# A change to a kernel

A Trainium2 kernel in Tile. Each change is traced through the code before it is run; then its result is given, and at the end why.

## The reference

~~~python
import numpy as np
def setup_inputs():
    batch, m, k, n = 16, 512, 1024, 768
    return {
        "x": np.random.randn(batch, m, k).astype(np.float32),
        "weight": np.random.randn(k, n).astype(np.float32),
        "bias": np.random.randn(n).astype(np.float32),
        "residual": np.random.randn(batch, m, n).astype(np.float32),
    }
def reference(x: np.ndarray, weight: np.ndarray, bias: np.ndarray,
              residual: np.ndarray) -> np.ndarray:
    return (np.matmul(x, weight) + bias + residual).astype(np.float32)
import numpy as _np_drawn
_drawn = setup_inputs
def setup_inputs():
    _np_drawn.random.seed(127224572)
    return _drawn()
~~~

## The kernel

This version passes the check below.

~~~python
from contextlib import ExitStack
import concourse.bass as bass
import concourse.tile as tile
from concourse import mybir
from concourse._compat import with_exitstack
FP32 = mybir.dt.float32
BF16 = mybir.dt.bfloat16
U32 = mybir.dt.uint32
P = 128
Q = 32
G = 8
B = 4
ORDER = ("x0a w0 bias w1 x0b r0 x1a x1b r1 x2 r2 x3 r3 x4 st0 st1 "
         "r4 x5 r5 st2 x6a x6b r6 x7a x7b r7 st3 st4+ st6 st7a st7b st7c").split()
PARTS = {"": (0, 8), "a": (0, 4), "b": (4, 8)}
LAST_PARTS = {"a": (0, 4), "b": (4, 6), "c": (6, 8)}
@with_exitstack
def kernel_body(
    ctx: ExitStack,
    tc: tile.TileContext,
    x: bass.AP,
    weight: bass.AP,
    bias: bass.AP,
    residual: bass.AP,
    out: bass.AP,
):
    nc = tc.nc
    stored = ctx.enter_context(nc.semaphore("st"))
    late = 16 * sum(name[:2] == "st" and int(name[2]) > 2 for name in ORDER)
    nc.scalar.sem_inc(stored, late)
    with tc.tile_critical(name="all", no_gpsimd_drain=True):
        emit(nc, ctx, x, weight, bias, residual, out, stored, late)
    nc.sync.wait_ge(stored, late)
def emit(nc, es, x, weight, bias, residual, out, stored, late):
    x2d = x.flatten_outer_dims()
    res2d = residual.flatten_outer_dims()
    out2d = out.flatten_outer_dims()
    M, K = x2d.shape
    N = weight.shape[1]
    R = K // P
    KH = K // 2
    n_sub = M // P
    n_grp = n_sub // G
    n_bat = n_sub // B
    chunks = [(0, 512), (512, N - 512)]
    sp, act, dve, pool, pe = nc.sync, nc.scalar, nc.vector, nc.gpsimd, nc.tensor
    def sbuf(name, shape, dtype):
        return es.enter_context(nc.sbuf_tensor(name, shape, dtype))
    R_SLOT, X_SLOT = G * N, G * K
    X1, X0 = 4 * R_SLOT, 4 * R_SLOT + X_SLOT
    data = sbuf("data", [P, X0 + X_SLOT], FP32)
    w_sb = sbuf("w_sb", [P, R, N], BF16)
    bias_rows = sbuf("bias_rows", [P, N], FP32)
    bias_bc = sbuf("bias_bc", [P, N], FP32)
    xb = sbuf("xb", [P, 2, B, R // 2, 2 * Q, 2], BF16)
    warm = sbuf("warm", [P, 1], FP32)
    tq = sbuf("tq", [P, B, R // 2, 2, Q], U32)
    xt = sbuf("xt", [P, 2, B, R // 2, P], U32)
    po = es.enter_context(nc.psum_tensor("po", [P, 4, 1024], FP32))
    sems = {"st": stored}
    def sem(name):
        if name not in sems:
            sems[name] = es.enter_context(nc.semaphore(name))
        return sems[name]
    def wait(eng, name, value):
        eng.wait_ge(sem(name), value)
    class Rising:
        def __init__(self, eng, name, first, step):
            self.eng, self.name, self.step = eng, name, step
            self.reg = eng.alloc_register(f"r_{name}")
            eng.reg_mov(self.reg, first)
        def wait(self):
            self.eng.wait_ge(sem(self.name), self.reg)
            self.eng.reg_add(self.reg, self.reg, self.step)
    EV0, TM0 = 2, 1
    def group(ap, g):
        return ap[g * G * P:(g + 1) * G * P, :].rearrange("(p j) k -> p j k", p=P)
    def span(start, size):
        return data[:, start:start + size] if isinstance(start, int) else data[:, bass.ds(start, size)]
    def x_rows(g, j, n):
        return span(X0 - (g % 2) * X_SLOT + j * K, n * K).rearrange("p (t k) -> p t k", k=K)
    def r_home(g):
        return (g % 4) * R_SLOT + ((g + 1) // n_grp) * (X0 - 3 * R_SLOT)
    def r_rows(start, j, n):
        return span(start + j * N, n * N).rearrange("p (j n) -> p j n", n=N)
    w_stage = span(3 * R_SLOT, R * N).rearrange("p (r n) -> p r n", n=N)
    w_rows = weight.rearrange("(p r) n -> p r n", p=P)
    def xb_words(c):
        return xb[:, c].rearrange("p t j a r -> p (t j a r)").bitcast(U32).rearrange(
            "p (t j q a) -> p t j q a", t=B, j=R // 2, q=2)
    def cast_x(g, half, c):
        part = x_rows(g, half * B, B)[:, :, c * KH:(c + 1) * KH]
        act.copy(out=xb[:, c],
                 in_=part.rearrange("p t (a j r) -> p t j a r", j=R // 2, r=2)).then_inc(sem("cast"), 1)
    def move_blocks(half, q):
        for m in range(P // Q):
            act.copy(out=xt[q * Q:(q + 1) * Q, half, :, :, m * Q:(m + 1) * Q],
                     in_=tq[m * Q:(m + 1) * Q, :, :, q]).then_inc(sem("mv"), 1)
    act.sem_inc(stored, -late)
    act.copy(out=warm[:], in_=nc.const_aps.tensor(0.0, [P, 1], FP32))
    xa, xo = Rising(act, "xa", 16, 16), Rising(act, "xb", 16, 16)
    tm, tqs = Rising(act, "tm", 1, 1), Rising(act, "tq", 1, 1)
    with act.Fori(0, n_grp) as g:
        for half, loaded in ((0, xa), (1, xo)):
            loaded.wait()
            cast_x(g, half, 0)
            tm.wait()
            cast_x(g, half, 1)
            tqs.wait()
            for q in (0, 1):
                move_blocks(half, q)
    def transpose_blocks():
        dve.transpose(out=tq[:], in_=xb_words(0)).then_inc(sem("tq"), 1)
    def transpose_and_move(half):
        for q in (2, 3):
            words = xb_words(1)[:, :, :, q % 2]
            for m in range(P // Q):
                ins = dve.transpose(out=xt[q * Q:(q + 1) * Q, half, :, :, m * Q:(m + 1) * Q],
                                    in_=words[m * Q:(m + 1) * Q])
        ins.then_inc(sem("tm"), 1)
    def evacuate(home, j, n):
        rt = r_rows(home, j, n)
        dve.tensor_add(out=rt, in0=po[:, j % 4:j % 4 + n, :N], in1=rt).then_inc(sem("ev"), 1)
    dve.memset(bias_rows[:], 0.0).then_inc(sem("ev"), EV0)
    dve.sem_inc(sem("tm"), TM0)
    wait(dve, "bias", 16)
    dve.stream_shuffle(out=bias_bc[:], in_=bias_rows[:], mask=[0] * 32).then_inc(sem("bb"), 1)
    cast, pt, res = Rising(dve, "cast", 1, 1), Rising(dve, "pt", 2, 2), Rising(dve, "r", 16, 16)
    with dve.Fori(0, n_grp) as g:
        for half in (0, 1):
            cast.wait()
            transpose_blocks()
            cast.wait()
            transpose_and_move(half)
            if half == 0:
                with dve.If(g > 0):
                    home = r_home(g - 1)
                    for j in (4, 6):
                        pt.wait()
                        evacuate(home, j, 2)
            else:
                res.wait()
                home = r_home(g)
                for j in (0, 2):
                    pt.wait()
                    evacuate(home, j, 2)
    last = r_home(n_grp - 1)
    wait(dve, "pt", n_sub - 2)
    evacuate(last, 4, 2)
    wait(dve, "add", 29)
    for j in (6, 7):
        wait(dve, "pt", n_sub - G + 1 + j)
        evacuate(last, j, 1)
    ev_end = EV0 + n_sub // 2 + 1
    for h in (0, 1):
        part = slice(h * (R // 2), (h + 1) * (R // 2))
        wait(pool, f"w{h}", 16)
        pool.tensor_copy(out=w_sb[:, part, :], in_=w_stage[:, part, :]).then_inc(sem("wc"), 1)
    wait(pool, "bb", 1)
    def add_bias(t):
        rt = r_rows(r_home(t // G), t % G, 2)
        pool.tensor_add(out=rt, in0=rt,
                        in1=bias_bc[:, None, :].to_broadcast((P, 2, N))).then_inc(sem("add"), 1)
    adds = 0
    added = {}
    for t in range(0, n_sub - 2, 2):
        wait(pool, "ev", EV0 + t // 2 + 1)
        add_bias(t)
        adds += 1
        added[t + 1] = adds
        if t == n_sub - G - 2:
            wait(pool, "r", 16 * n_grp)
            add_bias(n_sub - 2)
            adds += 1
            assert adds == 29
    landed = {}
    def load_into(name):
        before = landed.get(name, 0)
        landed[name] = before + 16
        if before:
            wait(sp, name, before)
        return name
    for name in ORDER:
        into = name
        if name == "bias":
            wait(sp, "ev", EV0)
            src, dst = bias[None, :].to_broadcast((P // Q, N)), bias_rows[0:P:Q, :]
        elif name[0] == "w":
            k0 = int(name[1]) * (R // 2)
            src, dst = w_rows[:, k0:k0 + R // 2, :], w_stage[:, k0:k0 + R // 2, :]
        elif name[0] == "x":
            g, part = int(name[1]), name[2:]
            j0, j1 = PARTS[part]
            if g > 1 and part != "b":
                wait(sp, "cast", 2 * (2 * g - 2))
            if g == 3:
                wait(sp, "wc", 2)
                whole = 16 * sum(n[0] == "x" and len(n) == 2 for n in ORDER)
                sp.sem_inc(sem("xb"), whole)
                landed["xb"] += whole
            into = load_into("xb" if part == "b" else "xa")
            src, dst = group(x2d, g)[:, j0:j1, :], x_rows(g, j0, j1 - j0)
        elif name[0] == "r":
            g = int(name[1])
            if g == n_grp - 1:
                wait(sp, "cast", 2 * (2 * g))
            elif g > 3:
                wait(sp, f"st{g - 4}", 16)
            into = load_into("r")
            src, dst = group(res2d, g), r_rows(r_home(g), 0, G)
        else:
            g, part = int(name[2]), name[3:]
            n = 2 if part == "+" else 1
            j0, j1 = (LAST_PARTS if g == n_grp - 1 else PARTS)[part.strip("+")]
            end = (g + n - 1) * G + j1
            if end == n_sub:
                wait(sp, "ev", ev_end)
            else:
                wait(sp, "add", added[end - 1])
            src, dst = r_rows(r_home(g), j0, j1 - j0), group(out2d, g)[:, j0:j1, :]
            if n > 1:
                src = span(r_home(g), n * R_SLOT).rearrange("p (g k) -> p g k", g=n)
                dst = out2d[g * G * P:(g + n) * G * P, :].rearrange(
                    "(g p j) n -> p g (j n)", g=n, p=P)
            if g > 2:
                into = "st"
        sp.dma_start(out=dst, in_=src).then_inc(sem(into), 16)
    wait(pe, "wc", 2)
    mv, tm, ev = Rising(pe, "mv", 8, 8), Rising(pe, "tm", TM0 + 1, 1), Rising(pe, "ev", 1, 1)
    with pe.Fori(0, n_bat) as b:
        mv.wait()
        tm.wait()
        for i in range(B):
            if i % 2 == 0:
                ev.wait()
            words = xt[:, bass.ds(b % 2, 1), i].rearrange("p o j m -> p (o j) m").bitcast(
                BF16).rearrange("p j (m r) -> p j r m", r=2)
            for k in range(R):
                lhsT = words[:, k // 2, k % 2, :]
                for c, (n0, nl) in enumerate(chunks):
                    dst, rhs = po[:, i, n0:n0 + nl], w_sb[:, k, n0:n0 + nl]
                    if c == 0:
                        ins = pe.matmul(dst, lhsT=lhsT, rhs=rhs, start=(k == 0), stop=(k == R - 1))
                    else:
                        ins = pe.add_instruction(mybir.InstMatmult(
                            name=nc.get_next_instruction_name(),
                            ins=[pe.lower_ap(rhs), pe.lower_ap(lhsT, for_matmul_weights=True)],
                            outs=[pe.lower_ap(dst)],
                            start_tensor_calc=(k == 0),
                            stop_tensor_calc=(k == R - 1),
                            tile_size=(P, P), tile_position=(0, 0), ldweights=False))
            ins.then_inc(sem("pt"), 1)
_INS = ['x', 'weight', 'bias', 'residual']
_OUTS = [((16, 512, 768), 'float32')]
def kernel(**inputs):
    import numpy as _np
    import concourse.bacc as _bacc
    import concourse.tile as _tile
    from concourse import mybir as _mybir
    from concourse.bass_utils import run_bass_kernel_spmd as _run
    nc = _bacc.Bacc("TRN2", target_bir_lowering=False, num_devices=1)
    arrays, args = {}, []
    for name in _INS:
        a = _np.ascontiguousarray(inputs[name])
        if a.dtype.kind in "iu":
            a = a.astype(_np.int64)
        arrays[f"in_{name}_dram"] = a
        args.append(nc.dram_tensor(f"in_{name}_dram", a.shape, _mybir.dt.from_np(a.dtype), kind="ExternalInput").ap())
    for i, (shape, dtype) in enumerate(_OUTS):
        dt = _mybir.dt.from_np(_np.dtype(dtype))
        args.append(nc.dram_tensor(f"out_{i}_dram", shape, dt, kind="ExternalOutput").ap())
    with _tile.TileContext(nc) as tc:
        kernel_body(tc, *args)
    r = _run(nc, [arrays], core_ids=[0])
    got = tuple(r.results[0][f"out_{i}_dram"] for i in range(len(_OUTS)))
    return got[0]
~~~

## The check

Each version is built for the chip and then run in the instruction-level simulator with its race detector on. The run must end, and the outputs must be finite and agree with the reference within bounds. A version can fail by a data race, a semaphore race, a deadlock, NaN or inf, wrong values, a read of memory that it has not written, or a refusal by the build. The simulator fills memory that was never written with NaN and refuses most reads of bytes that still belong to an earlier tile. Tile gives a tile its slot at its first write; tiles of one tag take their slots in the order in which the code first writes them, while other ready work may be reordered; a deadlock over slots is found when the kernel is built.

## Change 1, to the kernel above

~~~diff
--- before.py
+++ after.py
@@ -10,7 +10,7 @@
 Q = 32
 G = 8
 B = 4
-ORDER = ("x0a w0 bias w1 x0b r0 x1a x1b r1 x2 r2 x3 r3 x4 st0 st1 "
+ORDER = ("x0a w0 bias w1 x0b r0 x1a x1b r1 x2 r2 x3 r3 x4 st0+ "
          "r4 x5 r5 st2 x6a x6b r6 x7a x7b r7 st3 st4+ st6 st7a st7b st7c").split()
 PARTS = {"": (0, 8), "a": (0, 4), "b": (4, 8)}
 LAST_PARTS = {"a": (0, 4), "b": (4, 6), "c": (6, 8)}
@@ -74,7 +74,7 @@
             self.eng.reg_add(self.reg, self.reg, self.step)
     EV0, TM0 = 2, 1
     def group(ap, g):
-        return ap[g * G * P:(g + 1) * G * P, :].rearrange("(p j) k -> p j k", p=P)
+        return ap.rearrange("(p g j) k -> p g j k", p=P, j=G)[:, g]
     def span(start, size):
         return data[:, start:start + size] if isinstance(start, int) else data[:, bass.ds(start, size)]
     def x_rows(g, j, n):
@@ -205,7 +205,7 @@
             if g == n_grp - 1:
                 wait(sp, "cast", 2 * (2 * g))
             elif g > 3:
-                wait(sp, f"st{g - 4}", 16)
+                wait(sp, f"st{max(g - 4, 0) // 2 * 2}", 16)
             into = load_into("r")
             src, dst = group(res2d, g), r_rows(r_home(g), 0, G)
         else:
@@ -220,8 +220,7 @@
             src, dst = r_rows(r_home(g), j0, j1 - j0), group(out2d, g)[:, j0:j1, :]
             if n > 1:
                 src = span(r_home(g), n * R_SLOT).rearrange("p (g k) -> p g k", g=n)
-                dst = out2d[g * G * P:(g + n) * G * P, :].rearrange(
-                    "(g p j) n -> p g (j n)", g=n, p=P)
+                dst = out2d.rearrange("(p g j) n -> p g (j n)", p=P, j=G)[:, g:g + n]
             if g > 2:
                 into = "st"
         sp.dma_start(out=dst, in_=src).then_inc(sem(into), 16)
~~~

### Trace

1. The hunks, in order.
- `ORDER`: "st0 st1" becomes "st0+", one store of groups 0 and 1. Touches semaphores `st0`, `st1`, `add`, and the counts `late` and `whole`.
- `group`: group g, partition p, row j maps to DRAM row p·64 + g·8 + j instead of g·1024 + p·8 + j. Touches the x loads, residual loads and single stores.
- The wait before a residual load for g = 4, 5, 6: the name becomes `st{max(g - 4, 0) // 2 * 2}`.
- `dst` of the "+" stores: the new row mapping, sliced `[:, g:g + n]`.

2. Sizes. M = 8192, K = 1024, N = 768, n_sub = 64, n_grp = 8. R_SLOT = 6144 and X_SLOT = 8192 fp32, X1 = 24576, X0 = 32768. `r_home` gives 0, 6144, 12288, 18432 for g = 0..3, then 0, 6144, 12288 for g = 4..6, and 18432 + 14336 = 32768 for g = 7. No allocation changes.

3. `group` shapes. "(p g j) k" with p = 128, j = 8 leaves g = 8192/1024 = 8. `[:, g]` gives [128, 8, K] or [128, 8, N], the shape `[:, j0:j1, :]` expects. For g = 0, partition 1 holds rows 64..71; for g = 3, partition 5 holds rows 344..351; for g = 7, partition 127 holds rows 8184..8191. Every row is named once. Each partition's j rows remain one contiguous run, so the descriptor counts stay small.

4. Do x, residual and out agree? All three pass through `group(x2d, g)`, `group(res2d, g)`, `group(out2d, g)`. The product is row by row: the on-chip path takes x at (partition p, row j) to `po` partition p, added to `r_rows` at (p, j). That path works on SBUF positions only. `w_rows` and the bias do not use `group`. Row p·64 + g·8 + j of x meets the same row of residual and is stored to the same row of out.

5. The merged `dst`. "(p g j) n -> p g (j n)" gives [128, 8, 6144]; j and n are adjacent in DRAM, so the merge is legal. For "st0+": `src = span(0, 12288)` as [128, 2, 6144], covering homes 0 and 6144; `dst` is `[:, 0:2]`, rows p·64 + 0..15. For "st4+": home 0 again, `[:, 4:6]`, rows p·64 + 32..47. This matches `group`. The stores cover g = 0,1 / 2 / 3 / 4,5 / 6 / 7 in parts 0:4, 4:6, 6:8, with no overlap in out.

6. Parsing "st0+". `name[2]` = "0", `part` = "+", n = 2, `PARTS[""]` = (0, 8), `end` = 16, so `wait(sp, "add", added[15])`. The pool loop sets `added[t + 1]` at t = 14, the eighth add: value 8. Adds 1..8 cover tiles 0..15, each behind `wait(pool, "ev", EV0 + t // 2 + 1)`. Both groups are finished before the store reads them.

7. Which semaphore does it raise? `into = name` is "st0+", and `if g > 2: into = "st"` does not fire for g = 0. The DMA therefore ends in `then_inc(sem("st0+"), 16)`. "st4+" avoided this name because g = 4 redirects it to "st".

8. The waits. g = 4: 0 // 2 · 2 = 0, "st0". g = 5: 1 // 2 · 2 = 0, "st0". g = 6: 2 // 2 · 2 = 2, "st2", raised by the entry "st2". g = 7 takes the `cast` branch. Does anything raise "st0"? `sems` is keyed by the exact string, and `sem` allocates a fresh semaphore for an unknown name. `ORDER` no longer holds "st0", and no `sem_inc` names it. So `wait(sp, "st0", 16)` before "r4" is on a semaphore with no increment anywhere.

9. Can the run reach that wait cleanly? "st0+" needs `add` ≥ 8, hence `ev` ≥ 10: the evacuation of group 1 rows 6, 7, done by dve in trip g = 2, half 0, which needs x2 and r1, both issued earlier in `ORDER`. The preceding x4 waits for `cast` ≥ 12, reached from x0..x2. The store issues, and sp stops at "r4".

10. What follows. r4, x5 and all later entries are never issued. `r` stays at 64; dve in trip g = 4, half 1, does `res.wait()` for 80 and stops. act stops for lack of x5, pe for `mv` or `ev`, pool for `ev`.

11. Counts. `late` counts names with `int(name[2]) > 2`: st3, st4+, st6, st7a, st7b, st7c, 96 as before. `whole` counts x2..x5, 64, untouched. `assert adds == 29` does not depend on `ORDER`.

12. Weighing. The row remapping is consistent across loads and stores, and the accesses before "r4" keep their waits, so no race or wrong value is met earlier. The name mismatch, increment on "st0+" against wait on "st0", holds on every schedule. The forecast is a hang at the wait before the load of r4.

Verdict before the run: it deadlocks (chance of passing: 2 in 100).

### Result

The version deadlocked.

~~~text
DeadlockException: Deadlock detected!
simulate(): machine quiescent with 17 timeline(s) still parked — deadlock:
  core 0 I-152: parked on SemWait { wait: SyncWait { sync_type: semaphore, id: 111, ant_name: Some("r"), wait_mode: sem_ge_reg, wait_value: None, wait_reg: Some("DVE_r_r") }, receive_overhead_ns: 11 }
  core 0 I-206: parked on SemWait { wait: SyncWait { sync_type: semaphore, id: 107, ant_name: Some("ev"), wait_mode: sem_ge_imm, wait_value: Some(19), wait_reg: None }, receive_overhead_ns: 35 }
  core 0 I-268: parked on SemWait { wait: SyncWait { sync_type: semaphore, id: 117, ant_name: Some("st0"), wait_mode: sem_ge_imm, wait_value: Some(16), wait_reg: None }, receive_overhead_ns: 0 }
[cut]
~~~

## Trying a fix

Step 8 found it: I-268 is the wait on `st0` for 16 before "r4", while "st0+" raises `st0+`. I-152 (`r`) and I-206 (`ev`, 19) starve behind it. The store must raise the awaited name; stripping "+" in `into` mends this for any merged store.

~~~diff
--- before.py
+++ after.py
@@ -182,5 +182,5 @@
         return name
     for name in ORDER:
-        into = name
+        into = name.strip("+")
         if name == "bias":
             wait(sp, "ev", EV0)
~~~

The merged store now raises `st0` by 16, which releases r4 and r5; r6 still waits for `st2`. Both homes, 0 and 6144, are read by that one store, so one completion covers both reloads. "st4+" still goes to "st", and 96 stays right. The risk is a fault later than r4 that the deadlock hid, but r7, x7 and the last stores keep their old waits, and the row mapping agrees on all sides. Chance of passing: 94 in 100.

The patched version passed the check.

The run confirms that with the increment on `st0` every load and store after "r4" completes and the outputs agree; the patched version was not run on a chip. It cures the fault and gives up no part of the change. "for any merged store" is too wide: a merged "st1+" would raise `st1`, which no load awaits. Naming `st0+` in the waits of r4 and r5 would also mend it.

## Why change 1 failed

The rule comes from the code: `sem` keys `sems` by the exact string and allocates a new semaphore for an unknown name. Before the change `into = name` was safe, because "st0", "st1" and "st2" carried no suffix and "st4+" was redirected to "st".

A chip would hang too (not run): the Trainium skill, "Debugging Trainium Hangs", lists unsatisfiable semaphore waits as a cause of hangs.

The trace in hindsight. Steps 7 and 8 decided it, and both hold. The message confirms step 10 for the waits on `r` and `ev`. Its open "pe for `mv` or `ev`" resolves by count to `ev`: batch b = 9 has `mv` 80 and `tm` 11 but needs `ev` 19 against 18; that part of the message is cut. The patched version keeps the row remapping and passes, which bears out the row mapping of steps 3 to 5 in the simulator.

To carry over. When entries of a schedule list are merged or renamed and semaphore names are built from those strings, evaluate the exact name at the `then_inc` and at every wait. A lookup that allocates on an unknown name turns a mismatch into a wait that nothing meets.
